# A change to a kernel

A Trainium2 kernel in raw Bass. Each change is traced through the code before it is run; then its result is given, and at the end why.

## The inputs

From the reference program:

~~~python
D_MODEL = 2048
BATCH = 1
SEQ = 256
DEPTH = 1
CHUNK = 64
Q_BLOCK = 128
MLA_HEADS = 8
MLA_Q_LORA = 512
MLA_KV_LORA = 256
MLA_NOPE = 128
MLA_ROPE = 64
MLA_V = 128
ROPE_THETA = 10000.0
FOX_HEADS = 8
FOX_HEAD_DIM = 128
D_FF = 4 * D_MODEL
EPS = 1e-6
OFF_CQ = 0
OFF_CKV = OFF_CQ + MLA_Q_LORA
OFF_KR = OFF_CKV + MLA_KV_LORA
OFF_FQ = OFF_KR + MLA_ROPE
OFF_FK = OFF_FQ + FOX_HEADS * FOX_HEAD_DIM
OFF_FV = OFF_FK + FOX_HEADS * FOX_HEAD_DIM
OFF_FF = OFF_FV + FOX_HEADS * FOX_HEAD_DIM
OFF_G = OFF_FF + FOX_HEADS
D_IN = OFF_G + 2 * D_MODEL
kernel_name = "hybrid_mla_fox_gated_block"
_drawn_inputs = setup_inputs
def setup_inputs(seed: int = 0) -> dict:
    key = jax.random.key(seed)
    ks = jax.random.split(key, 20)
    f32 = jnp.float32
    def w(k, shape, fan_in):
        return jax.random.normal(k, shape, f32) * (fan_in ** -0.5)
    def gain(k, shape):
        return 1.0 + 0.02 * jax.random.normal(k, shape, f32)
    return {
        "x": jax.random.normal(ks[0], (BATCH, SEQ, D_MODEL), f32),
        "attn_norm": gain(ks[1], (DEPTH, D_MODEL)),
        "w_in": w(ks[2], (DEPTH, D_MODEL, D_IN), D_MODEL),
        "fox_f_bias": jax.random.uniform(ks[3], (DEPTH, FOX_HEADS), f32, 1.0, 6.0),
        "q_norm": gain(ks[4], (DEPTH, MLA_Q_LORA)),
        "w_uq": w(ks[5], (DEPTH, MLA_Q_LORA, MLA_HEADS * (MLA_NOPE + MLA_ROPE)), MLA_Q_LORA),
        "kv_norm": gain(ks[6], (DEPTH, MLA_KV_LORA)),
        "w_ukv": w(ks[7], (DEPTH, MLA_KV_LORA, MLA_HEADS * (MLA_NOPE + MLA_V)), MLA_KV_LORA),
        "w_mla_branch": w(ks[8], (DEPTH, MLA_HEADS * MLA_V, D_MODEL), MLA_HEADS * MLA_V),
        "w_fox_branch": w(ks[9], (DEPTH, FOX_HEADS * FOX_HEAD_DIM, D_MODEL), FOX_HEADS * FOX_HEAD_DIM),
        "w_out": w(ks[10], (DEPTH, D_MODEL, D_MODEL), D_MODEL),
        "mlp_norm": gain(ks[11], (DEPTH, D_MODEL)),
        "w_up": w(ks[12], (DEPTH, D_MODEL, D_FF), D_MODEL),
        "w_down": w(ks[13], (DEPTH, D_FF, D_MODEL), D_FF),
        "final_norm": gain(ks[14], (D_MODEL,)),
    }
def setup_inputs(seed=0):
    import zlib
    import numpy as np
    out = dict(_drawn_inputs(seed))
    spreads = {}
    factors = {'attn_norm': 8.0, 'q_norm': 8.0, 'kv_norm': 8.0, 'mlp_norm': 9.471, 'final_norm': 7.739}
    for name, (base, spread) in spreads.items():
        noise = np.random.default_rng([zlib.crc32(name.encode()), seed]).standard_normal(out[name].shape)
        drawn = base * np.exp(spread * noise) if base else spread * noise
        out[name] = __import__('jax').numpy.asarray(drawn.astype(out[name].dtype))
    for name, factor in factors.items():
        out[name] = (out[name] * factor).astype(out[name].dtype)
    return out
~~~

## The kernel

This version passes the check below. Parts that the changes do not touch are left out, as marked.

~~~python
import math
from contextlib import ExitStack
import numpy as np
import concourse.bass as bass
from concourse import mybir
F32 = mybir.dt.float32
F32R = mybir.dt.float32r
ALU = mybir.AluOpType
ACT = mybir.ActivationFunctionType
AX = mybir.AxisListType
P = 128
D = 2048
T = 256
TB = T // P
CHUNK = 64
HEADS = 8
DH = 128
ROPE = 64
Q_LORA, KV_LORA = 512, 256
# ... lines 20 to 22 left out
KT = D // P
KQ, KKV = Q_LORA // P, KV_LORA // P
# ... lines 25 to 31 left out
UNIT = 1024
SLABS, COLS = 4, 256
WIDE_SLABS, WIDE = 2, 512
# ... lines 35 to 42 left out
MLA_SCALE = 1.0 / math.sqrt(DH + ROPE)
MASKED = -3.0e38
FF = ROPE
FEATURE, NARROW, TOKEN = "feature", "narrow", "token"
class Group:
    def __init__(self, name, g, kind, u0, units, pair):
        self.name, self.g, self.kind, self.pair = name, g, kind, pair
        self.u0, self.units, self.last = u0, units, u0 + units - 1
def make_groups():
    groups = []
    state = {"u": 0, "main": 0}
    def add(name, g, kind, units, pair=None, shares_unit=False):
        if pair is None:
            pair = 2 * state["main"]
            state["main"] ^= 1
        u0 = state["u"] - units if shares_unit else state["u"]
        groups.append(Group(name, g, kind, u0, units, pair))
        state["u"] = u0 + units
    def short(name, g, pair, shares_unit=False):
        add(name, g, FEATURE, 1, pair, shares_unit)
# ... lines 63 to 66 left out
    for name in ("fq", "fk"):
        for g in range(HEADS * DH // COLS):
            add(name, g, FEATURE, KT // SLABS)
    for g in range(HEADS * DH // WIDE):
        add("fv", g, TOKEN, KT // WIDE_SLABS)
    for g in range(CHUNKS):
        add("gates", g, TOKEN, KT // WIDE_SLABS)
    this, other = 2 * state["main"], 2 - 2 * state["main"]
# ... lines 75 to 91 stand in the diff
    for g in range(CHUNKS):
        add("w_out", g, TOKEN, KT // WIDE_SLABS)
    for part in range(MLP_PARTS):
        for g in range(FF_CHUNKS):
            add(f"up{part}", g, TOKEN, KT // WIDE_SLABS)
        for g in range(CHUNKS):
            add(f"down{part}", g, TOKEN, K_FF // WIDE_SLABS)
    return groups, state["u"]
GROUPS, N_UNITS = make_groups()
BY = {(gr.name, gr.g): gr for gr in GROUPS}
RESID0 = {"w_out": 0, "down0": CHUNKS, "down1": 2 * CHUNKS}
def number_groups():
    n_low = n_token = n_gate = 0
    had = {}
    for gr in GROUPS:
        gr.before = had.get(gr.pair)
# ... lines 108 to 110 left out
        elif gr.name == "gates":
            gr.n, n_gate = n_gate, n_gate + 1
        elif gr.name not in RESID0:
            gr.n, n_token = n_token, n_token + 1
number_groups()
TURNED = [("y_mla", g) for g in range(CHUNKS - 1)] + [("w_out", g) for g in range(CHUNKS - 1)]
TURNED += [(f"up{part}", g) for part in range(MLP_PARTS) for g in range(FF_CHUNKS)]
TURN_NO = {key: n for n, key in enumerate(TURNED)}
# ... lines 119 to 135 stand in the diff
        if gr.name == "w_out" and gr.g == 0:
            after(TURN_M, "m turned", CHUNKS - 1)
        elif gr.name == "up0" and gr.g == 0:
            after(TURN_H, "h turned", CHUNKS - 1)
        if gr is GROUPS[-1]:
            continue
        if gr.name == "cq":
# ... lines 143 to 150 stand in the diff
            after(gr.last, "scored", 4)
    return due
DUE = make_due()
C_IDENT = 0
C_MASK_FOX = C_IDENT + P
C_MASK_MLA = C_MASK_FOX + 3 * P
C_COS = C_MASK_MLA + 3 * P
C_SIN = C_COS + T
C_ONE = C_SIN + T
C_EPS = C_ONE + 1
C_COUNT = C_EPS + 1
G_Q = 0
G_KV = G_Q + KQ
G_MLP = G_KV + KKV
G_FBIAS = G_MLP + KT
G_COUNT = G_FBIAS + 1
def constants():
# ... lines 168 to 177 left out
                                     np.arange(0, ROPE, 2, dtype=np.float32) / np.float32(ROPE))
    angle = (inv[p % half][:, None] * np.arange(T, dtype=np.float32)[None, :]).astype(np.float32)
    c[:, C_COS:C_COS + T] = np.cos(angle)
    c[:, C_SIN:C_SIN + T] = np.where(p % ROPE < half, -1.0, 1.0)[:, None] * np.sin(angle)
# ... lines 182 to 188 stand in the diff
        return nc.alloc_sbuf_tensor_at(name, [P, *shape], dt, offset=sbuf0 + offset)
    raw = at("raw", 0, RING, UNIT)
    hl = at("hl", 16 * kib, RING, 2, UNIT, dt=F32R)
    H = 48 * kib
    o_fox = at("o_fox", H, HEADS, 2, T, dt=F32R)
    resid = at("resid", H, TB, D)
    o = H + 16 * kib
    cst = at("cst", o, C_COUNT)
    gain = at("gain", o + 8 * kib, G_COUNT)
    cols = at("cols", o + 8 * kib + 512, 4, 4)
    part = at("part", o + 9 * kib, 2, 2, T)
# ... lines 200 to 206 stand in the diff
    A = o + 25 * kib
    x_hl = at("x_hl", A, KT, 2, T, dt=F32R)
# ... lines 209 to 216 stand in the diff
    cq_hl = at("cq_hl", B + 24 * kib, KQ, 2, T, dt=F32R)
    qn = at("qn", B, HEADS, T)
    kn = at("kn", B + 8 * kib, HEADS, T)
    v_mla = at("v_mla", B + 16 * kib, TB, HEADS * DH)
    m_hl = at("m_hl", B, KT, 2, T, dt=F32R)
    u_hl = at("u_hl", A, K_FF, 2, T, dt=F32R)
    C = B + 32 * kib
    x_in = at("x_in", C, KT + KT * T)
    gate = at("gate", C, 2 * CHUNKS, TB, WIDE)
    cq_z = at("cq_z", C, KQ, T)
    ckv_z = at("ckv_z", C + 4 * kib, KKV, T)
    cq_sq = at("cq_sq", C + 6 * kib, KQ, T)
    ckv_sq = at("ckv_sq", C + 10 * kib, KKV, T)
    cq_n = at("cq_n", C + 12 * kib, KQ, T)
    ckv_n = at("ckv_n", C + 16 * kib, KKV, T)
    kr_z = at("kr_z", C + 18 * kib, T)
    kr_swap = at("kr_swap", C + 19 * kib, T)
    ff_a = at("ff_a", C + 20 * kib, T)
# ... lines 235 to 240 stand in the diff
    E = C + 32 * kib
    ckv_hl = at("ckv_hl", E, KKV, 2, T, dt=F32R)
    turned = at("turned", E, 2, TB * WIDE)
    k_rope = at("k_rope", E + 4 * kib, 2, T)
    cum_q = at("cum_q", E + 6 * kib, HEADS, TB)
    rstd = at("rstd", E + 9 * kib, 3, T)
    std_col = at("std_col", E + 14 * kib, 5, TB)
    rstd_col = at("rstd_col", E + 14 * kib + 64, 5, TB)
    mean_col = at("mean_col", E + 14 * kib + 128, 2, TB)
    chunk_sq = at("chunk_sq", E + 14 * kib + 192, 2, TB, CHUNKS)
# ... lines 251 to 257 stand in the diff
        bank = ctx.enter_context(nc.psum_tensor("bank", [P, 8, 512], F32))
        unit_loaded = [sem(f"unit_loaded{i}") for i in range(RING)]
        unit_hi = sem("unit_hi")
        unit_split = sem("unit_split")
        unit_used = sem("unit_used")
        low_copied = sem("low_copied")
        summed = sem("summed")
        token_out = sem("token_out")
# ... lines 266 to 293 left out
        query_rope_ready = sem("query_rope_ready")
        ff_exp = sem("ff_exp")
        ff_ln = sem("ff_ln")
        ff_abs = sem("ff_abs")
        cum_ready = sem("cum_ready")
        cum_stored = sem("cum_stored")
        cum_in = sem("cum_in")
# ... lines 301 to 309 stand in the diff
        gate_done = sem("gate_done")
        merged = sem("merged")
        m_turned = sem("m_turned")
# ... lines 313 to 333 left out
        pool_step = sem("pool_step")
        qr_swapped = sem("qr_swapped")
        block = ctx.enter_context(nc.Block())
        X_NORM, Q_NORM, KV_NORM, MLP_NORM, LAST_NORM = range(5)
        NORM_BANK = {X_NORM: 7, Q_NORM: 4, KV_NORM: 5}
# ... lines 339 to 357 left out
        def _(sp):
            for n in range(RING):
# ... lines 360 to 365 left out
                sp.dma_start(x_in[:, c], x_t[:, c]).then_inc(x_loaded[n + 1], 16)
            for u in range(RING, N_UNITS):
                sp.wait_ge(unit_split, u - RING + 1)
                sp.dma_start(raw[:, slot_of(u)], stream[u]).then_inc(unit_loaded[slot_of(u)], 16)
                if u == BY["down1", 0].u0 + RING:
                    sp.wait_ge(unit_used, BY["down1", 0].u0)
                    sp.dma_start(gain_rows[:], final_gain.partition_broadcast(P)).then_inc(gain_rows_in, 16)
            for tb in range(TB):
                for i in range(2):
                    sp.wait_ge(final_right, 2 * tb + i + 1)
                    sp.dma_start(out_n[:, tb, chunk(2 + i)], final[:, tb, chunk(2 + i)]).then_inc(stored, 16)
            sp.wait_ge(stored, 16 * TB * CHUNKS)
        @block.gpsimd
        def _(pool):
            nc.gpsimd.memset(k_rope[:], 0.0).then_inc(zeroed, 1)
            pool.wait_ge(unit_split, BY["cq", 0].last + 2)
            for tb in range(TB):
                pool.dma_start(x_rows[:, tb], x_n[:, tb]).then_inc(x_rows_in[tb], 16)
            pool.wait_ge(qkv_squared, 1)
            nc.gpsimd.tensor_tensor(cq_sq[:, 0:2], cq_sq[:, 0:2], cq_sq[:, 2:4], ALU.add).then_inc(pool_step, 1)
            pool.wait_ge(pool_step, 1)
# ... lines 387 to 390 left out
            pool.dma_start(cum_rows, ff_c[FF:FF + HEADS]).then_inc(cum_stored, 16)
            pool.wait_ge(cum_stored, 16)
            pool.dma_start(cum_k[:].rearrange("p h t -> p (h t)"),
# ... lines 394 to 407 stand in the diff
                pool.wait_ge(blocks_turned, n + 1)
                pool.dma_start(turn_rows[n % 2], blocks[:]).then_inc(blocks_stored, 16)
                pool.wait_ge(blocks_stored, 16 * (n + 1))
# ... lines 411 to 419 left out
        def _(pe):
            def wait_for_banks(gr):
                had = gr.before
                if had is None:
                    return
                if gr.name == "uq_nope" and gr.g < 2:
                    pe.wait_ge(o_split, HEADS // 2)
                elif had.kind != TOKEN:
                    pe.wait_ge(summed, had.n + 1)
                elif had.name == "gates":
                    pe.wait_ge(gate_out, had.n + 1)
                elif had.name in RESID0:
                    pe.wait_ge(resid_done, RESID0[had.name] + had.g + 1)
                else:
                    pe.wait_ge(token_out, had.n + 1)
            def norm_sum(norm, tiles):
                b = NORM_BANK[norm]
                pe.wait_ge(q_squares_added, norm)
                for tb in range(TB):
                    for i, tile in enumerate(tiles):
                        last = nc.tensor.matmul(bank[:, b, T + tb:T + tb + 1], tile[:, tb * P:tb * P + P],
                                                cst[:, C_ONE:C_ONE + 1], start=i == 0, stop=i == len(tiles) - 1)
                last.then_inc(squares_summed, 1)
            def spread(norm):
                pe.wait_ge(rstd_col_done, norm + 1)
                for tb in range(TB):
                    last = nc.tensor.transpose(bank[:, NORM_BANK[norm], tb * P:tb * P + P],
# ... lines 447 to 454 left out
            def feature_units(gr, tile, first=0, last=None, before_unit=None):
                for i in range(first, gr.units if last is None else last):
# ... lines 457 to 460 left out
                    for s in range(SLABS):
# ... lines 462 to 464 left out
                        for b in range(2):
                            done = low_product(bank[:, gr.pair + b], slot_of(u), COLS * s + P * b, tile[:, k],
# ... lines 467 to 471 left out
            def first_groups(gr, other, tile):
                for i in range(gr.units):
                    u = gr.u0 + i
                    for s in range(WIDE_SLABS):
# ... lines 476 to 485 left out
                        for b, col in banks:
                            done = low_product(bank[:, b], slot_of(u), col, tile[:, k], k == KT - 1)
                    done.then_inc(unit_used, 1)
            def narrow_group(gr, tile):
                wait_for_banks(gr)
                for i in range(gr.units):
                    u = gr.u0 + i
                    pe.wait_ge(unit_split, u + 1)
                    for s in range(2 * SLABS):
                        k = 2 * SLABS * i + s
                        high_product(bank[:, gr.pair], slot_of(u), P * s, tile[:, k], k == 0)
                        done = low_product(bank[:, gr.pair], slot_of(u), P * s, tile[:, k],
                                           k == 2 * SLABS * gr.units - 1)
                    done.then_inc(unit_used, 1)
            def key_groups(gr, other, tile):
# ... lines 501 to 504 left out
                for half, one in enumerate((gr, other)):
                    for k in range(KKV):
# ... lines 507 to 509 left out
                        for b in range(2):
                            done = low_product(bank[:, one.pair + b], slot_of(u), col + P * b, tile[:, k],
                                               k == KKV - 1)
                done.then_inc(unit_used, 1)
            def token_products(gr, tile, i, s, tb):
                k = WIDE_SLABS * i + s
                high, low = (hl[:, slot_of(gr.u0 + i), n, WIDE * s:WIDE * s + WIDE] for n in range(2))
# ... lines 517 to 520 left out
            def token_units(gr, tile, first=0, last=None, before_unit=None):
                for i in range(first, gr.units if last is None else last):
                    u = gr.u0 + i
                    pe.wait_ge(unit_split, u + 1)
                    if before_unit is not None:
                        before_unit(i)
                    for s in range(WIDE_SLABS):
                        for tb in range(TB):
                            done = token_products(gr, tile, i, s, tb)
                    done.then_inc(unit_used, 1)
            def last_group(gr, tile):
# ... lines 532 to 534 left out
                for tb in range(TB):
                    for i in range(ahead, gr.units):
                        pe.wait_ge(unit_split, gr.u0 + i + 1)
                        for s in range(WIDE_SLABS):
                            done = token_products(gr, tile, i, s, tb)
                    done.then_inc(block_summed, 1)
            def token_group(gr, tile, **kw):
                wait_for_banks(gr)
                token_units(gr, tile, **kw)
            def scores(i, branch):
                done = i + 4 * (branch == "mla")
                if done:
                    pe.wait_ge(max_ready, done)
# ... lines 548 to 553 stand in the diff
                    for qs, ks, c0 in ((slice(0, P), slice(0, P), 0), (slice(P, T), slice(0, T), P)):
                        dst = bank[:, 4 + hh, c0:c0 + ks.stop]
                        if branch == "fox":
                            last = nc.tensor.matmul(dst, fq[:, h, qs], fk[:, h, ks], start=True, stop=True)
                        else:
# ... lines 559 to 599 stand in the diff
                        c0 = (f % 2) * T + tb * P
                        last = nc.tensor.transpose(bank[:, pair + f // 2, c0:c0 + P],
                                                   tile(tb, slice(P * f, P * f + P)), cst[:, C_IDENT:C_IDENT + P])
                return last
# ... lines 604 to 628 left out
            feature_group(BY["fq", 1], x_hl, before_unit=spread_q_kv)
            for g in (2, 3):
                feature_group(BY["fq", g], x_hl)
            for g in range(4):
                feature_group(BY["fk", g], x_hl)
# ... lines 634 to 640 stand in the diff
                feature_group(BY["uq_nope", g], cq_hl)
            for g in range(2):
# ... lines 643 to 652 stand in the diff
            for g in range(1, CHUNKS):
                token_group(BY["y_mla", g], o_mla)
            def m_ready(i):
                if i // 2 < CHUNKS - 1:
# ... lines 657 to 690 left out
        def _(act):
# ... lines 692 to 696 left out
            def unit_to_hi(u):
# ... lines 698 to 702 left out
                if u == 0:
                    x_to_hi(0)
                    act.wait_ge(first_loaded, 16)
                    nc.scalar.activation(hl[:, 0, 0, 0:WIDE], raw[:, 0, 0:WIDE], ACT.Copy).then_inc(first_hi, 1)
                    x_to_hi(1)
                    act.wait_ge(unit_loaded[0], 16)
                    nc.scalar.activation(hl[:, 0, 0, WIDE:], raw[:, 0, WIDE:], ACT.Copy).then_inc(unit_hi, 1)
                    return
                nc.scalar.activation(hl[:, slot, 0], raw[:, slot], ACT.Copy).then_inc(unit_hi, 1)
            def low_half(gr):
                act.wait_ge(unit_used, gr.last + 1)
                if gr.n >= 2:
                    act.wait_ge(summed, gr.n - 1)
# ... lines 716 to 718 left out
            def root(norm, sums, d):
                nc.scalar.activation(std_col[:, norm], sums, ACT.Sqrt, scale=1.0 / d,
                                     bias=cst[:, C_EPS:C_EPS + 1]).then_inc(std_done, 1)
            def norm_his(norm, kt, src, dst, gcol):
                for k in range(kt):
                    if k % 2 == 0:
                        act.wait_ge(normed, NORMED0[norm] + k // 2 + 1)
                    nc.scalar.activation(dst[:, k, 0], src[:, k], ACT.Copy,
                                         scale=gain[:, gcol + k:gcol + k + 1]).then_inc(norm_hi, 1)
            def exps(i):
                act.wait_ge(max_ready, i + 1)
                for hh in range(2):
                    for q, piece in ((0, slice(0, 1)), (1, slice(1, 3))):
                        c = 2 * q + hh
# ... lines 733 to 742 stand in the diff
                h = 2 * (i % 4)
                nc.scalar.activation(dst[:, h:h + 2, 0], bank[:, 6].rearrange("p (h t) -> p h t", h=2),
                                     ACT.Copy).then_inc(o_hi, 1)
# ... lines 746 to 751 stand in the diff
                ins.then_inc(gate_out, 1)
                if gr.g >= 4:
                    if gr.g == 4:
                        act.wait_ge(gate_out, 4)
                    nc.scalar.activation(gate[:, gr.g - 4], gate[:, gr.g - 4], ACT.Sigmoid).then_inc(gate_done, 1)
            def positive_part(gr):
                act.wait_ge(unit_used, gr.last + 1)
                act.wait_ge(blocks_turned, TURN_NO[gr.name, gr.g])
                nc.scalar.activation(full[:], bank[:, gr.pair:gr.pair + 2], ACT.Relu).then_inc(positive, 1)
            def hidden_hi(gr):
                n = TURN_NO[gr.name, gr.g]
                act.wait_ge(turned_in, 4 * 16 * (n + 1))
                nc.scalar.activation(tiles_of(u_hl, 4 * gr.g, 0), turned_chunk(n), ACT.Copy).then_inc(u_hi, 1)
            def square_chunk(gr, norm):
# ... lines 766 to 768 left out
                for tb in range(TB):
                    ins = nc.scalar.activation(square[:, tb], resid[:, tb, chunk(gr.g)], ACT.Square,
                                               accum_out=chunk_sq[:, norm, tb, gr.g:gr.g + 1])
                    ins.then_inc(resid_squared, 1)
            c = x_columns(X_PIECES[0])
            act.dma_start(x_in[:, c], x_t[:, c]).then_inc(x_loaded[0], 16)
            act.dma_start(gain[:], gains).then_inc(gain_in, 16)
# ... lines 776 to 782 left out
            def after(u):
                if u <= BY["cq", 0].last:
                    for k in (2 * u, 2 * u + 1):
                        if k > 1:
                            x_to_hi(k)
                if u == BY["ckv", 0].u0:
                    act.dma_start(cst[:], consts).then_inc(consts_in, 16)
                tb = u - BY["krff", 0].u0
                if 0 <= tb < TB:
                    act.wait_ge(x_rows_in[tb], 16)
                    nc.scalar.activation(x_rows[:, tb], x_rows[:, tb], ACT.Square,
                                         accum_out=row_sq[:, tb:tb + 1]).then_inc(rows_squared, 1)
# ... lines 795 to 826 left out
            def m_to_hi(g):
                if g < CHUNKS - 1:
                    n = TURN_NO["y_mla", g]
                    act.wait_ge(turned_in, 4 * 16 * (n + 1))
                    nc.scalar.activation(tiles_of(m_hl, 4 * g, 0), turned_chunk(n), ACT.Copy).then_inc(m_hi, 1)
                else:
                    act.wait_ge(m_turned, 1)
                    nc.scalar.activation(m_hl[:, 4 * g:4 * g + 4, 0],
                                         bank[:, 6:8].rearrange("p b (f t) -> p (b f) t", f=2),
                                         ACT.Copy).then_inc(m_hi, 1)
            def h_to_hi(g):
                if g < CHUNKS - 1:
                    act.wait_ge(h_gained, g + 1)
                    nc.scalar.activation(tiles_of(hn_hl, 4 * g, 0), turned_chunk(TURN_NO["w_out", g]),
                                         ACT.Copy).then_inc(h_hi, 1)
                else:
                    act.wait_ge(h_turned, 1)
                    for f in range(4):
                        k = 4 * g + f
                        nc.scalar.activation(hn_hl[:, k, 0], bank[:, 6 + f // 2, (f % 2) * T:(f % 2) * T + T],
                                             ACT.Copy, scale=gain[:, G_MLP + k:G_MLP + k + 1]).then_inc(h_hi, 1)
            for u in range(N_UNITS):
                before(u)
                unit_to_hi(u)
                after(u)
                for what, g in DUE[u]:
                    if what == "group":
# ... lines 854 to 861 stand in the diff
                        m_to_hi(g)
                    elif what == "h turned":
                        h_to_hi(g)
# ... lines 865 to 868 left out
            for tb in range(TB):
# ... lines 870 to 882 left out
                for i in range(2):
                    act.wait_ge(final_left, 2 * tb + i + 1)
                    act.dma_start(out_n[:, tb, chunk(i)], final[:, tb, chunk(i)]).then_inc(stored, 16)
        @block.vector
        def _(dve):
# ... lines 888 to 917 left out
            def qkv_rms():
# ... lines 919 to 925 left out
                nc.vector.tensor_tensor(both, both, x_col, ALU.mult).then_inc(rstd_col_done, 2)
            def take_rstd(norm):
                dve.wait_ge(rstd_spread, norm + 1)
                nc.vector.tensor_copy(rstd[:, norm], bank[:, NORM_BANK[norm], 0:T]).then_inc(rstd_ready, 1)
                dve.wait_ge(rstd_ready, norm + 1)
            def norm(norm, kt, src, tmp, dst, gcol):
                take_rstd(norm)
                for j in range(kt // 2):
                    nc.vector.tensor_tensor(tmp[:, 2 * j:2 * j + 2], src[:, 2 * j:2 * j + 2], rstd_both(norm),
                                            ALU.mult).then_inc(normed, 1)
# ... lines 936 to 941 left out
            def add_halves(gr):
                dve.wait_ge(low_copied, gr.n + 1)
                low, name, two = part[:, gr.n % 2], gr.name, slice(2 * gr.g, 2 * gr.g + 2)
                high = bank[:, gr.pair:gr.pair + 2, 0:T]
                if name == "krff":
                    nc.vector.tensor_tensor(zsum[:, 0], bank[:, gr.pair, 0:T], low[:, 0], ALU.add).then_inc(summed, 1)
                elif name == "fq":
                    nc.vector.scalar_tensor_tensor(zsum[:], high, FOX_SCALE, low, ALU.mult, ALU.add).then_inc(summed, 1)
                elif name == "uq_nope":
# ... lines 951 to 957 stand in the diff
                elif name in ("cq", "ckv"):
                    dst = cq_z if name == "cq" else ckv_z
                    nc.vector.tensor_tensor(dst[:, two], high, low, ALU.add).then_inc(summed, 1)
                else:
                    nc.vector.tensor_tensor(zsum[:], high, low, ALU.add).then_inc(summed, 1)
                if name in FROM_X:
                    dve.wait_ge(summed, gr.n + 1)
                    dst = {"fq": fq, "fk": fk}.get(name)
                    if name == "krff":
                        nc.vector.tensor_tensor(kr_z[:], zsum[:, 0], rstd[:, X_NORM], ALU.mult).then_inc(scaled, 1)
                    else:
                        nc.vector.tensor_tensor(dst[:, two], zsum[:], rstd_both(X_NORM), ALU.mult).then_inc(scaled, 1)
                    dve.wait_ge(scaled, gr.n - SCALED0 + 1)
            def swap_halves(dst, z, rows):
                for q in range(0, rows, 32):
                    ins = nc.vector.tensor_copy(dst[q:q + 32], z[q ^ 32:(q ^ 32) + 32])
                return ins
            def rotate_keys():
                r = slice(0, ROPE)
                then_wait(swap_halves(kr_swap, kr_z, ROPE))
                then_wait(nc.vector.tensor_tensor(kr_swap[r], kr_swap[r], cst[r, C_SIN:C_SIN + T], ALU.mult))
                then_wait(nc.vector.tensor_tensor(kr_z[r], kr_z[r], cst[r, C_COS:C_COS + T], ALU.mult))
                then_wait(nc.vector.tensor_tensor(k_rope[r, 0], kr_z[r], kr_swap[r], ALU.add))
                nc.vector.tensor_copy(k_rope[ROPE:, 1], k_rope[r, 0]).then_inc(key_rope_ready, 1)
            def forget_logits():
                f = slice(FF, P)
                then_wait(nc.vector.tensor_scalar(ff_a[f], kr_z[f], gain[f, G_FBIAS:G_FBIAS + 1], None, ALU.add))
                then_wait(nc.vector.scalar_tensor_tensor(ff_b[f], ff_a[f], -1.0, ff_a[f], ALU.mult, ALU.max))
                nc.vector.tensor_scalar(ff_a[f], ff_a[f], 0.0, None, ALU.min).then_inc(ff_abs, 1)
                dve.wait_ge(ff_abs, 1)
            def forget_sums():
                f = slice(FF, P)
                dve.wait_ge(ff_ln, 1)
                then_wait(nc.vector.tensor_tensor(ff_a[f], ff_a[f], ff_b[f], ALU.subtract))
                nc.vector.tensor_tensor_scan(ff_c[f], cst[f, C_ONE:C_ONE + 1].broadcast_to([P - FF, T]), ff_a[f], 0.0,
# ... lines 993 to 998 stand in the diff
                        h = 2 * i + hh
                        for tb, piece in ((0, slice(0, 1)), (1, slice(1, 3))):
                            cs = slice(piece.start * P, piece.stop * P)
                            ins = nc.vector.scalar_tensor_tensor(
                                prob[:, hh, piece].rearrange("p k q -> p (k q)"), bank[:, 4 + hh, cs],
                                cum_q[:, h, tb:tb + 1], cum_k[:, h, 0:cs.stop - cs.start], ALU.add, ALU.subtract)
                    then_wait(ins)
                    mask = cst[:, C_MASK_FOX:C_MASK_FOX + P].unsqueeze(1).unsqueeze(1).broadcast_to([P, 2, 2, P])
                    then_wait(nc.vector.tensor_tensor(prob[:, :, 0:3:2], prob[:, :, 0:3:2], mask, ALU.add))
                else:
                    mask = cst[:, C_MASK_MLA:C_MASK_MLA + 3 * P].unsqueeze(1).broadcast_to([P, 2, 3 * P])
                    then_wait(nc.vector.tensor_tensor(prob[:].rearrange("p h k q -> p h (k q)"), bank[:, 4:6, 0:3 * P],
                                                      mask, ALU.add))
                nc.vector.tensor_reduce(cols[:, 0, 0:2], prob[:, :, 0], AX.X, ALU.max)
                then_wait(nc.vector.tensor_reduce(cols[:, 0, 2:4], prob[:, :, 1:3].rearrange("p h k q -> p h (k q)"),
                                                  AX.X, ALU.max))
                nc.vector.tensor_scalar(cols[:, 1], cols[:, 0], -1.0, None, ALU.mult).then_inc(max_ready, 1)
            def normalize(i):
                dve.wait_ge(exp_done, 4 * (i + 1))
                then_wait(nc.vector.reciprocal(cols[:, 3], cols[:, 2]))
                for hh in range(2):
                    for q, piece in ((0, slice(0, 1)), (1, slice(1, 3))):
# ... lines 1021 to 1027 stand in the diff
                h = 2 * (i % 4)
                nc.vector.tensor_tensor(dst[:, h:h + 2, 1], bank[:, 6].rearrange("p (h t) -> p h t", h=2),
# ... lines 1030 to 1036 stand in the diff
                    dve.wait_ge(blocks_stored, 16 * n)
                nc.vector.transpose(blocks[:].rearrange("p (q k b j) -> p k b q j", q=4, k=4, b=TB),
                                    tile.rearrange("p b (k q j) -> p k b q j", k=4, q=4)).then_inc(blocks_turned, 1)
            def turned_to_lo(n, tile, k0):
# ... lines 1041 to 1045 left out
            def square_rms():
                dve.wait_ge(resid_squared, TB * CHUNKS)
                then_wait(nc.vector.tensor_reduce(mean_col[:, 0], chunk_sq[:, 0], AX.X, ALU.add))
                then_wait(nc.vector.tensor_scalar(mean_col[:, 0], mean_col[:, 0], 1.0 / D, EPS, ALU.mult, ALU.add))
                nc.vector.reciprocal(rstd_col[:, MLP_NORM], mean_col[:, 0]).then_inc(rstd_col_done, 1)
                dve.wait_ge(rstd_col_done, MLP_NORM + 1)
            def take_tokens(gr):
                dve.wait_ge(unit_used, gr.last + 1)
                both, c = bank[:, gr.pair:gr.pair + 2], chunk(gr.g)
                if gr.name == "fv":
                    for tb in range(TB):
                        ins = nc.vector.tensor_scalar(v_fox[:, tb, c], bank[:, gr.pair + tb],
# ... lines 1058 to 1065 stand in the diff
                    nc.vector.tensor_tensor(gate[:, CHUNKS + gr.g], gate[:, CHUNKS + gr.g], both,
                                            ALU.mult).then_inc(token_out, 1)
                elif gr.name == "y_mla":
                    nc.vector.tensor_tensor(gate[:, gr.g], gate[:, gr.g], both, ALU.mult).then_inc(token_out, 1)
                    dve.wait_ge(token_out, gr.n + 1)
# ... lines 1071 to 1082 left out
                elif gr.name in HIDDEN0:
                    dve.wait_ge(positive, HIDDEN0[gr.name] + gr.g + 1)
                    nc.vector.tensor_tensor(full[:], full[:], both, ALU.mult).then_inc(token_out, 1)
                    dve.wait_ge(token_out, gr.n + 1)
# ... lines 1087 to 1089 left out
                else:
                    for tb in range(TB):
                        ins = nc.vector.scalar_tensor_tensor(resid[:, tb, c], bank[:, gr.pair + tb],
# ... lines 1093 to 1110 left out
            def h_to_lo(g):
                if g < CHUNKS - 1:
                    n = TURN_NO["w_out", g]
                    dve.wait_ge(turned_in, 4 * 16 * (n + 1))
                    gains = gain[:, G_MLP + 4 * g:G_MLP + 4 * g + 4]
                    for n_b in range(TB):
                        ins = nc.vector.tensor_tensor(
# ... lines 1118 to 1122 left out
                else:
                    for f in range(4):
# ... lines 1125 to 1127 left out
                        ins = nc.vector.scalar_tensor_tensor(
# ... lines 1129 to 1134 left out
            def after(u):
                if u <= BY["cq", 0].last:
                    for k in (2 * u, 2 * u + 1):
                        if k > 1:
                            x_to_lo(k)
# ... lines 1140 to 1203 left out
def pack_stream(w_in, w_uq, w_ukv, w_mla_branch, w_fox_branch, w_out, w_up, w_down):
# ... lines 1205 to 1219 left out
    stream = np.empty((N_UNITS, P, UNIT), w_in.dtype)
    u0, units = BY["cq", 0].u0, BY["cq", 0].units
    v = of["cq"].reshape(units, WIDE_SLABS, P, Q_LORA)
    stream[u0:u0 + units] = v.transpose(0, 2, 1, 3).reshape(units, P, UNIT)
    for gr in GROUPS:
# ... lines 1225 to 1230 left out
        first = UNIT // 2 if gr.name == "ukv_k" and gr.g % 2 else 0
        stream[gr.u0:gr.last + 1, :, first:first + slabs * width] = v
    return stream
def kernel(x, attn_norm, w_in, fox_f_bias, q_norm, w_uq, kv_norm, w_ukv,
# ... lines 1235 to 1238 left out
    stream = pack_stream(a(w_in)[0], a(w_uq)[0], a(w_ukv)[0], a(w_mla_branch)[0], a(w_fox_branch)[0],
                         a(w_out)[0], a(w_up)[0], a(w_down)[0])
    x_t = np.concatenate([a(attn_norm)[0].reshape(KT, P).T,
                          a(x)[0].T.reshape(KT, P, T).transpose(1, 0, 2).reshape(P, KT * T)], axis=1)
    x_n = np.ascontiguousarray(a(x)[0].reshape(TB, P, D).transpose(1, 0, 2))
    gains = np.zeros((P, G_COUNT), np.float32)
    for col, g in ((G_Q, a(q_norm)[0]), (G_KV, a(kv_norm)[0]),
                   (G_MLP, a(mlp_norm)[0])):
        gains[:, col:col + g.size // P] = g.reshape(-1, P).T
    for row in range(FF, P, HEADS):
        gains[row:row + HEADS, G_FBIAS] = a(fox_f_bias)[0]
    nc = bacc.Bacc("TRN2", target_bir_lowering=False, num_devices=1)
# ... lines 1251 to 1257 stand in the diff
    r = run_bass_kernel_spmd(nc, [arrays], core_ids=[0])
    y = r.results[0]["out_n"]
    return np.ascontiguousarray(y.transpose(1, 0, 2).reshape(T, D))[None]
~~~

## The check

Each version is built for the chip and then run in the instruction-level simulator with its race detector on. The run must end, and the outputs must be finite and agree with the reference within bounds. A version can fail by a data race, a semaphore race, a deadlock, NaN or inf, wrong values, a read of memory that it has not written, or a refusal by the build. The simulator fills memory that was never written with NaN and refuses most reads of bytes that still belong to an earlier tile.

## Change 1, to the kernel above

~~~diff
--- before.py
+++ after.py
@@ -75,17 +75,14 @@
     add("gates", 4, TOKEN, KT // WIDE_SLABS, this)
     for g, pair in enumerate((4, 6, other, 4)):
         short("uq_nope", g, pair)
-    add("gates", 5, TOKEN, KT // WIDE_SLABS, this)
-    short("uq_rope", 0, 6)
-    short("ukv_k", 0, 4)
-    short("ukv_k", 1, other, shares_unit=True)
-    add("gates", 6, TOKEN, KT // WIDE_SLABS, this)
-    short("uq_rope", 1, 4)
-    short("ukv_k", 2, 6)
-    short("ukv_k", 3, other, shares_unit=True)
+    for g in range(2):
+        add("gates", 5 + g, TOKEN, KT // WIDE_SLABS, this)
+        short("uq_rope", g, 6)
+        short("ukv_k", 2 * g, 4)
+        short("ukv_k", 2 * g + 1, other, shares_unit=True)
+        add("ukv_v", g, TOKEN, KKV // WIDE_SLABS, 6)
     add("gates", 7, TOKEN, KT // WIDE_SLABS, this)
-    add("ukv_v", 0, TOKEN, KKV // WIDE_SLABS, other)
-    add("ukv_v", 1, TOKEN, KKV // WIDE_SLABS, 6)
+    state["main"] ^= 1
     for name in ("y_fox", "y_mla"):
         for g in range(CHUNKS):
             add(name, g, TOKEN, HEADS // WIDE_SLABS)
@@ -119,17 +116,18 @@
 TURN_UNITS = 6
 TURN_M = BY["w_out", 0].u0 + 2
 TURN_H = BY["up0", 0].u0 + 2
+SCORES_IN = {("gates", 0): 1, ("gates", 1): 2, ("gates", 2): 3,
+             ("gates", 7): 5, ("y_fox", 0): 6, ("y_fox", 1): 7}
 def make_due():
     due = [[] for _ in range(N_UNITS)]
     def after(unit, what, g):
         due[min(unit + RING, N_UNITS - 1)].append((what, g))
     for gr in GROUPS:
         middle = gr.u0 + gr.units // 2 - 1
-        if gr.name in ("gates", "y_fox") and gr.g < 4:
-            pair = gr.g if gr.name == "gates" else 4 + gr.g
-            after(middle, "turned", pair)
-            if gr.g < 3:
-                after(middle, "scored", pair + 1)
+        if (gr.name, gr.g) in SCORES_IN:
+            after(middle, "scored", SCORES_IN[gr.name, gr.g])
+        if gr.name == "y_fox" and gr.g >= 2:
+            after(middle, "mixed", 4 + gr.g)
         if (gr.name, gr.g) in TURN_NO:
             what = {"y_mla": "m turned", "w_out": "h turned"}.get(gr.name, "u turned")
             after(gr.last + TURN_UNITS, what, gr.g if gr.name[:2] != "up" else gr)
@@ -143,8 +141,12 @@
             after(BY["ckv", 0].last - RING, "group", gr)
         else:
             after(gr.last - (gr.units == 1), "group", gr)
-        if gr.name in ("gates", "y_fox") and gr.g < 4:
-            after(gr.last, "mixed", pair)
+        if gr.name == "gates" and gr.g < 4:
+            after(gr.last, "mixed", gr.g)
+        elif gr.name == "gates" and gr.g == 7:
+            after(gr.last, "mixed", 4)
+        elif gr.name == "y_fox" and gr.g == 0:
+            after(gr.last, "mixed", 5)
         elif gr.name == "fv" and gr.g == 1:
             after(gr.last, "scored", 0)
         elif gr.name == "ukv_v" and gr.g == 1:
@@ -182,7 +184,7 @@
     c[:, C_ONE] = 1.0
     c[:, C_EPS] = EPS
     return c
-def program(nc, stream, x_t, x_n, consts, gains, final_gain, cum_rows, turn_rows, out_n):
+def program(nc, stream, x_t, x_n, consts, gains, final_gain, cum_rows, prob_rows, turn_rows, out_n):
     sbuf0 = (nc.sbuf_base + 511) // 512 * 512
     kib = 1024
     def at(name, offset, *shape, dt=F32):
@@ -200,7 +202,7 @@
     zsum = at("zsum", o + 13 * kib, 2, T)
     square = at("square", o + 15 * kib, TB, WIDE)
     prob = at("prob", o + 19 * kib, 2, 3, P)
-    prob_t = at("prob_t", o + 22 * kib, 2, 3, P)
+    prob_t = [at(f"prob_t{i}", o + offset * kib, 4, 2, 3, 32) for i, offset in enumerate((22, 15))]
     full = at("full", o + 9 * kib, TB, WIDE)
     blocks = at("blocks", o + 19 * kib, TB * WIDE)
     assert C_COUNT * 4 <= 8 * kib and G_COUNT * 4 <= 512
@@ -209,8 +211,6 @@
     o_mla = at("o_mla", A, HEADS, 2, T, dt=F32R)
     B = A + 32 * kib
     x_rows = at("x_rows", B, TB, D)
-    qr_z = at("qr_z", B + 16 * kib, 2, 2, T)
-    qr_swap = at("qr_swap", B + 20 * kib, 2, 2, T)
     fq = at("fq", B, HEADS, T)
     fk = at("fk", B + 8 * kib, HEADS, T)
     v_fox = at("v_fox", B + 16 * kib, TB, HEADS * DH)
@@ -235,6 +235,8 @@
     ff_b = at("ff_b", C + 21 * kib, T)
     ff_c = at("ff_c", C + 22 * kib, T)
     cum_k = at("cum_k", C + 24 * kib, HEADS, T)
+    qr_z = at("qr_z", C + 28 * kib, 2, T)
+    qr_swap = at("qr_swap", C + 30 * kib, 2, T)
     hn_hl = at("hn_hl", C, KT, 2, T, dt=F32R)
     gain_rows = at("gain_rows", C, D)
     final = at("final", C + 16 * kib, TB, D)
@@ -251,7 +253,8 @@
     row_sq = at("row_sq", E + 14 * kib + 256, TB)
     mean_qkv = at("mean_qkv", E + 14 * kib + 288, 2, TB)
     qr = at("qr", E + 15 * kib, HEADS // 2, T)
-    assert sbuf0 + E + 19 * kib <= nc.sbuf_usable_end, (sbuf0 + E + 19 * kib, nc.sbuf_usable_end)
+    prob_blocks = at("prob_blocks", E + 19 * kib, 2 * 3 * P)
+    assert sbuf0 + E + 22 * kib <= nc.sbuf_usable_end, (sbuf0 + E + 22 * kib, nc.sbuf_usable_end)
     ctx = ExitStack()
     with ctx:
         sem = lambda name: ctx.enter_context(nc.semaphore(name))
@@ -301,9 +304,10 @@
         scored = sem("scored")
         max_ready = sem("max_ready")
         exp_done = sem("exp_done")
-        prob_ready = sem("prob_ready")
-        transposed = sem("transposed")
-        prob_t_ready = sem("prob_t_ready")
+        normalized = sem("normalized")
+        prob_turned = sem("prob_turned")
+        prob_stored = sem("prob_stored")
+        prob_in = sem("prob_in")
         mixed = sem("mixed")
         o_hi = sem("o_hi")
         o_split = sem("o_split")
@@ -394,14 +398,31 @@
                            cum_rows.rearrange("h t -> (h t)").partition_broadcast(P)).then_inc(cum_in, 16)
             pool.dma_start(cum_q[:], cum_rows.rearrange("h (b p) -> p h b", b=TB),
                            allow_slow_non_contiguous=True).then_inc(cum_in, 16)
+            def take_probs(n):
+                rows, run = prob_rows[n % 2], 2 * 3 * 32
+                pool.wait_ge(prob_turned, n + 1)
+                pool.dma_start(rows, prob_blocks[:]).then_inc(prob_stored, 16)
+                pool.wait_ge(prob_stored, 16 * (n + 1))
+                if n:
+                    pool.wait_ge(prob_in, 4 * 16 * n)
+                if n >= 2:
+                    pool.wait_ge(mixed, n - 1)
+                for q in range(4):
+                    pool.dma_start(prob_t[n % 2][32 * q:32 * q + 32].rearrange("p a h k j -> p a (h k j)"),
+                                   rows[:, run * q:run * q + run].rearrange("(a p) e -> p a e", a=4)
+                                   ).then_inc(prob_in, 16)
+            for n in range(4):
+                take_probs(n)
             for g in range(2):
                 pool.wait_ge(qr_swapped, g + 1)
                 table = lambda c: cst[:, c:c + T].unsqueeze(1).broadcast_to([P, 2, T])
-                nc.gpsimd.tensor_tensor(qr_swap[:, g], qr_swap[:, g], table(C_SIN), ALU.mult).then_inc(pool_step, 1)
-                nc.gpsimd.tensor_tensor(qr_z[:, g], qr_z[:, g], table(C_COS), ALU.mult).then_inc(pool_step, 1)
+                nc.gpsimd.tensor_tensor(qr_swap[:], qr_swap[:], table(C_SIN), ALU.mult).then_inc(pool_step, 1)
+                nc.gpsimd.tensor_tensor(qr_z[:], qr_z[:], table(C_COS), ALU.mult).then_inc(pool_step, 1)
                 pool.wait_ge(pool_step, 2 * (g + 1) + 1)
-                nc.gpsimd.tensor_tensor(qr[:, 2 * g:2 * g + 2], qr_z[:, g], qr_swap[:, g],
+                nc.gpsimd.tensor_tensor(qr[:, 2 * g:2 * g + 2], qr_z[:], qr_swap[:],
                                         ALU.add).then_inc(query_rope_ready, 1)
+            for n in range(4, 8):
+                take_probs(n)
             pool.wait_ge(unit_used, BY["y_fox", CHUNKS - 1].last + 1)
             pool.dma_start(resid[:], x_n).then_inc(resid_in, 16)
             for n in range(len(TURNED)):
@@ -548,6 +569,8 @@
                 if branch == "mla":
                     pe.wait_ge(key_rope_ready, 1)
                     pe.wait_ge(query_rope_ready, 1 + i // 2)
+                    if i == 0:
+                        pe.wait_ge(summed, BY["ukv_k", 2].n + 1)
                     pe.wait_ge(summed, BY["ukv_k", i].n + 1)
                 for hh in range(2):
                     h = 2 * i + hh
@@ -559,41 +582,28 @@
                             nc.tensor.matmul(dst, qn[:, h, qs], kn[:, h, ks], start=True, stop=False)
                             last = nc.tensor.matmul(dst, qr[:, i, qs], k_rope[:, hh, ks], start=False, stop=True)
                 last.then_inc(scored, 1)
-            def transposes(i, branch):
-                done = i + 4 * (branch == "mla")
-                pe.wait_ge(prob_ready, done + 1)
-                if branch == "mla" and i == 0:
-                    pe.wait_ge(token_out, BY["ukv_v", 1].n + 1)
-                if done:
-                    pe.wait_ge(o_split, done)
-                for hh in range(2):
-                    for piece in range(3):
-                        last = nc.tensor.transpose(bank[:, 6 + hh, piece * P:piece * P + P],
-                                                   prob[:, hh, piece], cst[:, C_IDENT:C_IDENT + P])
-                last.then_inc(transposed, 1)
             def mix(i, branch):
                 v = v_fox if branch == "fox" else v_mla
-                if branch == "fox" and i == 0:
-                    pe.wait_ge(token_out, BY["fv", 1].n + 1)
-                pe.wait_ge(prob_t_ready, i + 4 * (branch == "mla") + 1)
+                n = i + 4 * (branch == "mla")
+                if i == 0:
+                    pe.wait_ge(token_out, BY["fv" if branch == "fox" else "ukv_v", 1].n + 1)
+                if n:
+                    pe.wait_ge(o_split, n)
+                pe.wait_ge(prob_in, 4 * 16 * (n + 1))
                 for hh in range(2):
                     cs = slice((2 * i + hh) * DH, (2 * i + hh + 1) * DH)
                     nc.tensor.matmul(bank[:, 6, hh * T:hh * T + T], v[:, 0, cs],
-                                     prob_t[:, hh, 0:2].rearrange("p b q -> p (b q)"), start=True, stop=False)
+                                     prob_t[n % 2][:, :, hh, 0:2].rearrange("p a k j -> p k a j"),
+                                     start=True, stop=False)
                     last = nc.tensor.matmul(bank[:, 6, hh * T + P:hh * T + T], v[:, 1, cs],
-                                            prob_t[:, hh, 2], start=False, stop=True)
+                                            prob_t[n % 2][:, :, hh, 2], start=False, stop=True)
                 last.then_inc(mixed, 1)
-            def attend(name, tile, branch):
-                scores(0, branch)
-                for i in range(4):
-                    gr = BY[name, i]
-                    wait_for_banks(gr)
-                    token_units(gr, tile, last=gr.units // 2)
-                    transposes(i, branch)
-                    if i < 3:
-                        scores(i + 1, branch)
-                    token_units(gr, tile, first=gr.units // 2)
-                    mix(i, branch)
+            def halves(name, g, tile, between):
+                gr = BY[name, g]
+                wait_for_banks(gr)
+                token_units(gr, tile, last=gr.units // 2)
+                between()
+                token_units(gr, tile, first=gr.units // 2)
             def turn(tile, pair):
                 for f in range(4):
                     for tb in range(TB):
@@ -634,7 +644,12 @@
             for g in range(2):
                 token_group(BY["fv", g], x_hl)
             pe.wait_ge(scaled, BY["fk", 3].n - SCALED0 + 1)
-            attend("gates", x_hl, "fox")
+            scores(0, "fox")
+            for i in range(3):
+                halves("gates", i, x_hl, lambda: scores(i + 1, "fox"))
+                mix(i, "fox")
+            token_group(BY["gates", 3], x_hl)
+            mix(3, "fox")
             token_group(BY["gates", 4], x_hl)
             pe.wait_ge(norm_split, KQ + KKV)
             for g in range(HEADS * DH // COLS):
@@ -643,10 +658,15 @@
                 token_group(BY["gates", 5 + g], x_hl)
                 feature_group(BY["uq_rope", g], cq_hl)
                 key_groups(BY["ukv_k", 2 * g], BY["ukv_k", 2 * g + 1], ckv_hl)
-            token_group(BY["gates", 7], x_hl)
-            for g in range(2):
                 token_group(BY["ukv_v", g], ckv_hl)
-            attend("y_fox", o_fox, "mla")
+            scores(0, "mla")
+            halves("gates", 7, x_hl, lambda: scores(1, "mla"))
+            mix(0, "mla")
+            halves("y_fox", 0, o_fox, lambda: scores(2, "mla"))
+            mix(1, "mla")
+            halves("y_fox", 1, o_fox, lambda: scores(3, "mla"))
+            halves("y_fox", 2, o_fox, lambda: mix(2, "mla"))
+            halves("y_fox", 3, o_fox, lambda: mix(3, "mla"))
             def mla_ready(i):
                 pe.wait_ge(o_split, HEADS // 2 + i + 1)
             token_group(BY["y_mla", 0], o_mla, before_unit=mla_ready)
@@ -733,10 +753,6 @@
                         nc.scalar.activation(prob[:, hh, piece], prob[:, hh, piece], ACT.Exp,
                                              bias=cols[:, 1, c:c + 1],
                                              accum_out=cols[:, 2, c:c + 1]).then_inc(exp_done, 1)
-            def prob_t_copy(i):
-                act.wait_ge(transposed, i + 1)
-                nc.scalar.activation(prob_t[:], bank[:, 6:8, 0:3 * P].rearrange("p b (k q) -> p b k q", k=3),
-                                     ACT.Copy).then_inc(prob_t_ready, 1)
             def out_hi(i):
                 dst = o_fox if i < 4 else o_mla
                 act.wait_ge(mixed, i + 1)
@@ -746,6 +762,8 @@
             def gate_chunk(gr):
                 act.wait_ge(unit_used, gr.last + 1)
                 func = ACT.Copy if gr.g < 4 else ACT.Sigmoid
+                if gr.g == 7:
+                    act.wait_ge(query_rope_ready, 2)
                 for tb in range(TB):
                     ins = nc.scalar.activation(gate[:, gr.g, tb], bank[:, gr.pair + tb], func,
                                                scale=rstd_col[:, X_NORM, tb:tb + 1])
@@ -854,8 +872,6 @@
                         take(g)
                     elif what == "scored":
                         exps(g)
-                    elif what == "turned":
-                        prob_t_copy(g)
                     elif what == "mixed":
                         out_hi(g)
                     elif what == "m turned":
@@ -951,7 +967,9 @@
                     nc.vector.scalar_tensor_tensor(qn[:, two], high, MLA_SCALE, low, ALU.mult,
                                                    ALU.add).then_inc(summed, 1)
                 elif name == "uq_rope":
-                    nc.vector.scalar_tensor_tensor(qr_z[:, gr.g], high, MLA_SCALE, low, ALU.mult,
+                    if gr.g:
+                        dve.wait_ge(query_rope_ready, gr.g)
+                    nc.vector.scalar_tensor_tensor(qr_z[:], high, MLA_SCALE, low, ALU.mult,
                                                    ALU.add).then_inc(summed, 1)
                 elif name == "ukv_k":
                     nc.vector.tensor_tensor(kn[:, two], high, low, ALU.add).then_inc(summed, 1)
@@ -993,6 +1011,8 @@
                                              ALU.mult, ALU.add).then_inc(cum_ready, 1)
             def maxima(i):
                 dve.wait_ge(scored, i + 1)
+                if i:
+                    dve.wait_ge(prob_turned, i)
                 if i < 4:
                     dve.wait_ge(cum_in, 32)
                     for hh in range(2):
@@ -1021,7 +1041,12 @@
                         c = 2 * q + hh
                         ins = nc.vector.tensor_scalar(prob[:, hh, piece], prob[:, hh, piece],
                                                       cols[:, 3, c:c + 1], None, ALU.mult)
-                ins.then_inc(prob_ready, 1)
+                ins.then_inc(normalized, 1)
+                dve.wait_ge(normalized, i + 1)
+                if i:
+                    dve.wait_ge(prob_stored, 16 * i)
+                nc.vector.transpose(prob_blocks[:].rearrange("p (q n j) -> p n q j", q=4, j=32),
+                                    prob[:].rearrange("p h k (q j) -> p (h k) q j", q=4)).then_inc(prob_turned, 1)
             def out_lo(i):
                 dst = o_fox if i < 4 else o_mla
                 dve.wait_ge(o_hi, i + 1)
@@ -1030,7 +1055,7 @@
                                         dst[:, h:h + 2, 0].bitcast(F32), ALU.subtract).then_inc(o_split, 1)
             def swap_queries(gr):
                 dve.wait_ge(summed, gr.n + 1)
-                swap_halves(qr_swap[:, gr.g], qr_z[:, gr.g], P).then_inc(qr_swapped, 1)
+                swap_halves(qr_swap, qr_z, P).then_inc(qr_swapped, 1)
             def turn_blocks(name, g, tile):
                 n = TURN_NO[name, g]
                 if n:
@@ -1058,8 +1083,6 @@
                                                       rstd_col[:, X_NORM, tb:tb + 1], None, ALU.mult)
                     ins.then_inc(token_out, 1)
                 elif gr.name == "ukv_v":
-                    if gr.g == 0:
-                        dve.wait_ge(query_rope_ready, 2)
                     nc.vector.tensor_copy(v_mla[:, :, c], both).then_inc(token_out, 1)
                 elif gr.name == "y_fox":
                     dve.wait_ge(gate_done, gr.g + 1)
@@ -1251,7 +1274,8 @@
     arrays = {"weights": stream, "x_t": x_t, "x_n": x_n, "consts": constants(), "gains": gains,
               "final_gain": a(final_norm)}
     aps = [nc.dram_tensor(k, v.shape, F32, kind="ExternalInput").ap() for k, v in arrays.items()]
-    for name, shape in (("cum_rows", (HEADS, T)), ("turn_rows", (2, P, TB * WIDE))):
+    for name, shape in (("cum_rows", (HEADS, T)), ("prob_rows", (2, P, 2 * 3 * P)),
+                        ("turn_rows", (2, P, TB * WIDE))):
         aps.append(nc.dram_tensor(name, shape, F32, kind="Internal").ap())
     out_n = nc.dram_tensor("out_n", (P, TB, D), F32, kind="ExternalOutput").ap()
     program(nc, *aps, out_n)
~~~

### Trace

1. Hunks in order.
 - Groups: `ukv_v` g follows `ukv_k` on pair 6; `uq_rope` 1 moves to 6 and `ukv_k` 2 to 4; `state["main"] ^= 1`.
 - `SCORES_IN`, `DUE`: new places for "scored" and "mixed"; "turned" is gone.
 - `prob_rows` DRAM; `prob_t` becomes two buffers, at o+22 and o+15 KiB; `qr_z`, `qr_swap` shrink and move to C+28, C+30; `prob_blocks` at E+19.
 - Semaphores `normalized`, `prob_turned`, `prob_stored`, `prob_in` replace three.
 - Pool: `take_probs`, single-buffer rotary. PE: `transposes` removed, new `mix`, `halves`, new order. ACT: `prob_t_copy` removed, gate 7 wait. DVE: waits, 32×32 transpose. Host: `prob_rows`.

2. Space in KiB: H=48, o=64, A=89, B=121, C=153, E=185. `prob_blocks` is 768·4=3072 bytes, ending at E+22=207 KiB=211968 bytes. The Trainium skill (SBUF) gives about 208 KiB usable, leaving a margin of about 850 bytes before `sbuf0` is rounded up. `nc.sbuf_base` is not printed. `qr` ends at E+19, so nothing is overlapped there.

3. Overlays. `prob_t[1]`, o+15..18, lies under `square` (o+15..19). The printed writer is `square_chunk`, for the residual; ACT has by then waited `mixed` 8 in `out_hi(7)`. `blocks` (o+19..23) covers `prob` and part of `prob_t[0]`; DVE's `out_lo(7)` waited `o_hi` 8, behind `mixed` 8, behind the last `prob_in`, behind `prob_turned` 8. Both are ordered.

4. `qr_z` and `qr_swap`, C+28..32, share bytes with `cum_k` heads 4..7 (8 KiB from C+24) and with `gate[:, 7]`. `cum_k` is last read by DVE's `maxima(3)`, which is followed by `then_wait`, before DVE writes `qr_z`. Gate 7 is written after `act.wait_ge(query_rope_ready, 2)`, and the second add is the last reader of both buffers. Closed.

5. Does `uq_rope` 1 overwrite `qr_z` while Pool still reads it? DVE waits `query_rope_ready` ≥ 1, raised by Pool's g=0 add, which reads both buffers. Pool's g=1 multiplies wait `qr_swapped` 2. `pool_step` counts stay 1+2(g+1). Pool reaches g=0 after `take_probs(3)`, needing `mixed` 2 and `prob_turned` 4, fox work done before `uq_nope` passes `o_split` 4. No cycle.

6. The removed `query_rope_ready` wait at `ukv_v` protected `v_mla` (B+16..24) from the old `qr_z`. For the write of `v_mla`, those bytes now matter only against `v_fox`, last read by fox mix 3. DVE's `out_lo(3)` is behind `mixed` 4, before `ukv_v` 0. Closed.

7. Pair 6: `uq_nope` 1 → `uq_rope` 0 → `ukv_v` 0 → `uq_rope` 1 → `ukv_v` 1 → mix. `wait_for_banks` takes `summed` after feature groups and `token_out` after `ukv_v` 0. mix(0,"mla") waits `token_out` of `ukv_v` 1. Pair 4 goes `uq_nope` 3, `ukv_k` 0, `ukv_k` 2, scores; the added wait on `summed` of `ukv_k` 2 covers the last step. The waits in `key_groups` are left out. Pair `other`: `ukv_k` 3 then `y_fox` 0, by the flip of `main`; `y_fox` 1 takes `this` after gates 7, by `gate_out` 8.

8. Can `ukv_v` 1 stall? RING is 4 (16 KiB of 4 KiB slots). With `uq_rope` 1 as unit U, its "group" is due at U+3. PE stops before U+2 for `summed`; splitting U+3 needs only slot U-1, already used. For scores(0,"mla"), `ukv_k` 2 (unit U+1) is due at U+4, whose slot needs unit U. Both proceed.

9. MLA schedule. "scored" 4 is due at gates7.u0+3; scores(1) comes after that unit and needs `max_ready` 5. "scored" 5 is due at gates7.last. mix(0) needs `prob_in` 320. "mixed" 4 is due at y_fox0.last, and mix(1), after y_fox0, needs `o_split` 5. "scored" 6 is due at y_fox1.u0+1, where scores(3) needs `max_ready` 7. "mixed" 5 is due at y_fox1.last, ahead of mix(2), which needs `o_split` 6. "scored" 7 is due at y_fox2.u0+1, before mix(2) in y_fox2's middle; its scores precede it on PE. "mixed" 6 is due at y_fox3.u0+1, and mix(3) after that unit needs `o_split` 7. "mixed" 7 is due at y_mla0.u0+1, and `mla_ready(3)` needs 8 at unit 3. Each wait is met by work at or before a unit already split. The DVE dispatch of "scored" is left out.

10. Fox: "scored" 0 is due at gates0.u0+3, "scored" 1 at gates0.last, and "mixed" 0 at gates1.u0+3, before mix(1) wants `o_split` 1. The lambda is called inside `halves` in the same trip, so `i` is right.

11. `o_mla` (A..A+16) covers `x_hl` tiles 0..7, which gates 7 reads. mix(0,"mla") is issued after all of gates 7. The Trainium skill (TensorE) says matmuls complete in program order, so `mixed` 5 implies those reads ended before `out_hi(4)` writes.

12. `take_probs`, n=0: turned 1, store, wait 16, four loads, `prob_in` 64. n=2: the store overwrites `prob_rows[0]`, whose loads were waited as `prob_in` ≥ 64 in n=1; then `prob_in` ≥ 128 and `mixed` ≥ 1 free `prob_t[0]`. n=7: `prob_in` 448, `mixed` 6. Four DMAs share `prob_in`, but no later batch is issued before the full earlier count, so the partial-increment hazard of the DMA page does not arise. DVE rewrites `prob_blocks` after `prob_stored` 16·i; `maxima(i)` rewrites `prob` after `prob_turned` i.

13. Layout. DVE transposes 32×32 blocks: `prob_blocks[32a+r, q, n, j]` = `prob[32a+j, n, 32q+r]`. Load q takes columns 192q..192q+192 and puts (a,r) at partition 32q+r, so `prob_t[32q+r, a, h, k, j]` is the probability of query 32a+j and key 32q+r. The moving view `p k a j` gives column 128k+32a+j: query block 0 then 1 against key block 0, as `v[:, 0]` wants. Piece 2 has 128 columns for `v[:, 1]`. Values are right.

14. Operands: the SBUF halves of the loads start at partitions 0, 32, 64, 96 with partitions in dim 0 and 192 contiguous elements. Moving operands are [P,2,4,32] and [P,4,32] against outputs [P,256] and [P,128]; element counts agree. Whether the builder insists on equal shapes is not printed, and the Trainium skill does not say. The transpose has fewer dims than the existing `turn_blocks` one, and its two sides are both [P,6,4,32].

15. Accumulation in bank 6: hh=0 finishes its two products before hh=1's `start=True` clears the bank's bits, and hh=0 is not accumulated again. Columns T..T+P of hh=1 are written fresh.

16. No fault follows from the printed lines. The riskiest access is the reload of `prob_t[n % 2]`, closed by `pool.wait_ge(mixed, n - 1)` and `pe.wait_ge(prob_in, 4 * 16 * (n + 1))`. What remains is the small space margin, the multi-dimensional moving operand and the hidden DVE dispatch. The forecast is a pass.

Verdict before the run: it passes the check (chance of passing: 80 in 100).

### Result

The version passed the check. It also gave the right result on a Trainium2 chip.

## Why change 1 passed

A near version failed with a data race:

~~~text
PsumBankConflict: PSUM bank conflict (core 0): Activation READ(bank) and the earlier PE WRITE(bank) both use PSUM bank 4, partitions 0-31, and nothing orders them: the earlier instruction is PE instruction #1807 and engine Activation is only synchronized with PE instructions through #1791.
Prior Instruction I-3341 :  PE Matmult out=[dt.float32@bank_set+2176:[[4096, 128], [1, 256]]] in=[dt.float32@k_rope_97_set:[[512, 128], [1, 256]], dt.float32@qr_106_set+128:[[1024, 128], [1, 128]]] start_tensor_calc=False stop_tensor_calc=True tile_size=(128, 128) tile_position=(0, 0) 
[cut]
~~~

From that version to this one:

~~~diff
--- before.py
+++ after.py
@@ -570,4 +570,6 @@
                     pe.wait_ge(key_rope_ready, 1)
                     pe.wait_ge(query_rope_ready, 1 + i // 2)
+                    if i == 0:
+                        pe.wait_ge(summed, BY["ukv_k", 2].n + 1)
                     pe.wait_ge(summed, BY["ukv_k", i].n + 1)
                 for hh in range(2):
~~~

The easiest place to break is PSUM pair 4. The change moves `ukv_k` 2 from pair 6 to pair 4, the banks that `scores(0, "mla")` fills. `ukv_k` 0 and 2 share the pair, so waiting only for `BY["ukv_k", i].n + 1` with i = 0 leaves the sums of group 2 open. The wait on `BY["ukv_k", 2].n + 1` closes that.

Without it, the near version failed. The message names a PE write at element 2176 = 4·512 + 128, with `k_rope` from its start and `qr` from offset 128. That is the second query block of head 0 in `scores(0, "mla")`. The Activation read of bank 4 is likely the copy in `low_half` for `ukv_k` 2, since the message does not name its group.

Before the change, `ukv_v` 1 followed `ukv_k` 2 on pair 6, so `wait_for_banks` waited for its `summed`. Now `ukv_v` 1 follows `uq_rope` 1 and waits only for that.

The deciding rule comes from the message and agrees with the Trainium skill (PSUM): two engines on one bank and quadrant must be ordered, whatever the columns. The near version on a chip is not run.

The trace in hindsight. The forecast was right. Step 7 decided it: it followed pair 4 through `uq_nope` 3, `ukv_k` 0, `ukv_k` 2 and the scores, and closed the last handover with the added wait. It did not say that the older protection came through `ukv_v` 0, which followed `ukv_k` 3 on pair `other`, and `ukv_v` 1. Recounted: `E` + 22 KiB is 211968 bytes, "scored" 4 falls at gates7.u0+3, and `take_probs(7)` waits for 448 and 6. 

The `key_groups` waits in step 7 and the DVE dispatch in step 9 rested on left-out lines. Step 14 left open whether the builder takes unequal operand shapes. The pass settles that, and the space assert, for this build.

To carry over. When a change moves a matmul group to another PSUM pair, list each pair's users again in issue order, and check that the next writer waits for the new last reader, including where an earlier `wait_for_banks` on another pair had given that wait by the way.
